# A change to a kernel

A Trainium2 kernel in Tile. Each change is traced through the code before it is run; then its result is given, and at the end why.

## The inputs

From the reference program:

~~~python
D_MODEL = 1024
BATCH = 1
SEQ = 1024
DEPTH = 1
DEC_BATCH = 1
DEC_SEQ = 64
PAST_LEN = 256
CHUNK = 64
GLA_HEADS = 4
GLA_DK = 32
GLA_DV = 64
GLA_RANK = 16
GLA_TAU = 16.0
S5_GROUPS = 16
S5_CH = 16
S5_STATE = 64
S5_DT_MIN = 0.001
S5_DT_MAX = 0.1
FOX_HEADS = 8
FOX_HD = 64
FOX_BIAS_INIT = 4.0
Q_BLOCK = 128
MEM_TOKENS = 256
MEM_HEADS = 4
MEM_HD = 256
D_FF = 2816
CONV_W = 3
LN_EPS = 1e-5
DN_ALPHA = (2 * DEPTH) ** 0.25
DN_BETA = (8 * DEPTH) ** -0.25
GLA_W = GLA_HEADS * GLA_DV
S5_W = S5_GROUPS * S5_CH
FOX_W = FOX_HEADS * FOX_HD
MIX_W = GLA_W + S5_W + FOX_W
IN_SPLITS = (GLA_HEADS * GLA_DK, GLA_HEADS * GLA_DK, GLA_W, GLA_W, GLA_RANK, S5_W, FOX_W, FOX_W, FOX_W, FOX_HEADS)
IN_COL_SCALE = (1.0, 1.0, DN_BETA, 1.0, 1.0, 1.0, 1.0, 1.0, DN_BETA, 1.0)
N_IN = sum(IN_SPLITS)
kernel_name = 'hybrid_gla_s5_fox_streaming_encoder_step'
_first_inputs = setup_inputs
_narrow_inputs = setup_inputs
~~~

The reference program's inputs, by name, type and shape:

~~~text
x_prompt: float32 [1, 1024, 1024]
x_sample: float32 [1, 64, 1024]
mem_prompt: float32 [1, 256, 1024]
state_gla: float32 [1, 1, 4, 32, 64]
state_s5_re: float32 [1, 1, 16, 64]
state_s5_im: float32 [1, 1, 16, 64]
cache_fox_k: float32 [1, 1, 256, 8, 64]
cache_fox_v: float32 [1, 1, 256, 8, 64]
cache_fox_logf: float32 [1, 1, 256, 8]
cache_mem_k: float32 [1, 1, 256, 4, 256]
cache_mem_v: float32 [1, 1, 256, 4, 256]
state_ffn_conv: float32 [1, 1, 2, 5632]
ln_in_g: float32 [1024]
ln_in_b: float32 [1024]
w_in: float32 [1, 1024, 2584]
gla_w_a2: float32 [1, 16, 128]
gla_b_a: float32 [1, 128]
gla_norm_g: float32 [1, 64]
s5_lam_re: float32 [1, 16, 64]
s5_lam_im: float32 [1, 16, 64]
s5_log_dt: float32 [1, 16, 64]
s5_b_re: float32 [1, 16, 64, 16]
s5_b_im: float32 [1, 16, 64, 16]
s5_c_re: float32 [1, 16, 16, 64]
s5_c_im: float32 [1, 16, 16, 64]
s5_d: float32 [1, 256]
s5_w_glu: float32 [1, 256, 256]
s5_b_glu: float32 [1, 256]
fox_b_f: float32 [1, 8]
w_mix_out: float32 [1, 1024, 1024]
ln1_g: float32 [1, 1024]
ln1_b: float32 [1, 1024]
mem_w_q: float32 [1, 1024, 1024]
mem_w_k: float32 [1, 1024, 1024]
mem_w_v: float32 [1, 1024, 1024]
mem_w_o: float32 [1, 1024, 1024]
ln2_g: float32 [1, 1024]
ln2_b: float32 [1, 1024]
ffn_w_up: float32 [1, 1024, 5632]
ffn_conv_w: float32 [1, 3, 5632]
ffn_conv_b: float32 [1, 5632]
ffn_w_down: float32 [1, 2816, 1024]
ln3_g: float32 [1, 1024]
ln3_b: float32 [1, 1024]
~~~

## The kernel

This version passes the check below. Parts that the changes do not touch are left out, as marked.

~~~python
import math
from contextlib import ExitStack
import concourse.bass as bass
import concourse.tile as tile
from concourse import mybir
from concourse._compat import with_exitstack
from concourse.masks import make_identity
F32 = mybir.dt.float32
F32R = mybir.dt.float32r
BF16 = mybir.dt.bfloat16
I32 = mybir.dt.int32
U8 = mybir.dt.uint8
AF = mybir.ActivationFunctionType
ALU = mybir.AluOpType
AX = mybir.AxisListType
ADD, SUB, MUL, MIN, MAX = ALU.add, ALU.subtract, ALU.mult, ALU.min, ALU.max
T = 1088
TP = 1024
NT = 9
KD = 8
DFF = 2816
NF = DFF // 128
EXT = 1092
EPS = 1e-5
ALPHA = 2.0 ** 0.25
MAGIC = 12582912.0
NEG = 1.0e30
def bc(ap, axis, n):
    a = ap.unsqueeze(axis)
    shape = list(a.shape)
    shape[axis] = n
    return a.broadcast_to(shape)
class Arena:
    def __init__(self, ap):
        self.ap = ap
        self.pos = 0
        self.size = ap.shape[1]
    def __call__(self, *dims, parts=None):
        n = 1
        for d in dims:
# ... lines 41 to 43 left out
        self.pos += n
        if parts is not None:
            a = a[0:parts]
        if len(dims) == 1:
            return a
        names = [f"d{i}" for i in range(len(dims))]
        return a.rearrange(f"p ({' '.join(names)}) -> p {' '.join(names)}", **{m: d for m, d in zip(names, dims)})
@with_exitstack
def hybrid_layer(ctx: ExitStack, tc: tile.TileContext, I, O):
    nc = tc.nc
    V, S, G, PE, SY = nc.vector, nc.scalar, nc.gpsimd, nc.tensor, nc.sync
    mem = ctx.enter_context(tc.tile_pool(name="mem", bufs=1))
    psum = ctx.enter_context(tc.tile_pool(name="psum", bufs=1, space=bass.MemoryType.PSUM))
    dram = ctx.enter_context(tc.tile_pool(name="dram", bufs=1, space=bass.MemoryType.DRAM))
    def region(tag, cols, dtype, name):
        return mem.tile([128, cols], dtype, tag=tag, name=name)
    def psd(name="psd"):
        return psum.tile([128, 2, 512], F32, tag="D", name=name, bufs=2)
    def pst(name="pst"):
        return psum.tile([128, 512], F32, tag="T", name=name, bufs=2)
    turn = [0]
    def pse(name="pse", tag=None):
        turn[0] ^= 1
        return psum.tile([128, 512], F32, tag=tag or "EF"[turn[0]], name=name)
    def slot(shape, dtype, name):
        return mem.tile(shape, dtype, tag="sp", name=name, bufs=4)
    def small(shape, name, dtype=F32, bufs=2):
        return mem.tile(shape, dtype, tag=name, name=name, bufs=bufs)
    ident = mem.tile([128, 128], F32, tag="ident", name="ident")
    make_identity(nc, ident)
    identb = mem.tile([128, 128], BF16, tag="identb", name="identb")
    V.tensor_copy(out=identb, in_=ident)
    maskb = mem.tile([128, 128], BF16, tag="maskb", name="maskb")
    G.memset(maskb, 0.0)
    G.affine_select(out=maskb, in_=maskb, pattern=[[-1, 128]], compare_op=ALU.is_ge, fill=NEG, base=0,
                    channel_multiplier=1)
    gmask = mem.tile([128, 128], U8, tag="gmask", name="gmask")
    gmf = mem.tile([128, 128], F32, tag="misc", name="gmf")
    G.memset(gmf, 1.0)
    G.affine_select(out=gmf, in_=gmf, pattern=[[1, 128]], compare_op=ALU.is_ge, fill=0.0, base=0, channel_multiplier=-1)
    G.memset(gmf[0:64, 64:128], 0.0)
    V.tensor_copy(out=gmask, in_=gmf)
    def split_weights(src, n, name, eng=None):
        raw = mem.tile([128, 1024], F32, tag="raw", name=name + "_raw", bufs=2)
        hi = mem.tile([128, 1024], F32R, tag="whi", name=name + "_hi", bufs=4)
        lo = mem.tile([128, 1024], F32R, tag="wlo", name=name + "_lo", bufs=4)
        SY.dma_start(out=raw[:, :n], in_=src)
        S.activation(out=hi[:, :n], in_=raw[:, :n], func=AF.Copy)
        (eng or G).tensor_tensor(out=lo[:, :n], in0=raw[:, :n], in1=hi[:, :n].bitcast(F32), op=SUB)
        return hi, lo
    def rstd_of(v, n, scale, name):
        ve = small([128, n], name + "_ve")
        yi = small([128, n], name + "_yi", I32)
        y = small([128, n], name + "_y")
        t = small([128, n], name + "_t")
        V.tensor_scalar(out=ve, in0=v, scalar1=scale, scalar2=EPS, op0=MUL, op1=ADD)
        V.tensor_scalar(out=yi, in0=ve.bitcast(I32), scalar1=1, scalar2=None, op0=ALU.logical_shift_right)
        V.tensor_scalar(out=y.bitcast(I32), in0=yi, scalar1=-1.0, scalar2=float(0x5F3759DF), op0=MUL, op1=ADD)
        for _ in range(3):
            V.tensor_tensor(out=t, in0=y, in1=y, op=MUL)
            V.scalar_tensor_tensor(out=t, in0=t, scalar=-0.5, in1=ve, op0=MUL, op1=MUL)
            V.scalar_tensor_tensor(out=y, in0=t, scalar=1.5, in1=y, op0=ADD, op1=MUL)
        return y
    def load_ln(g, b):
        t = mem.tile([128, 2, 1024], F32, tag="lnw", name="lnw")
        SY.dma_start(out=t[:, 0, :], in_=g.partition_broadcast(128))
        SY.dma_start(out=t[:, 1, :], in_=b.partition_broadcast(128))
        return t[:, 0, :], t[:, 1, :]
    def layer_norm(x, lnw, split=None, mul=None, acc=None):
        mv = small([128, 2], "ln_mv")
        if acc:
            V.tensor_scalar(out=mv[:, 0:1], in0=acc[0], scalar1=-1.0 / 1024, scalar2=None, op0=MUL)
            S.activation(out=acc[1], in_=x, func=AF.Square, bias=mv[:, 0:1], accum_out=mv[:, 1:2])
        else:
            st = small([128, 2, 6], "ln_st")
            for c in range(2):
                V.bn_stats(out=st[:, c, :], in_=x[:, 512 * c:512 * c + 512])
            V.bn_aggr(out=mv, in_=st)
        if split:
            V.scalar_tensor_tensor(out=x, in0=x, scalar=mv[:, 0:1], in1=lnw[0], op0=SUB, op1=MUL)
        y = rstd_of(mv[:, 1:2], 1, 1.0 / 1024 if acc else 1.0, "ln")
        if split:
            for c in range(2):
                h = slice(512 * c, 512 * c + 512)
                V.scalar_tensor_tensor(out=x[:, h], in0=x[:, h], scalar=y, in1=lnw[1][:, h], op0=MUL, op1=ADD)
                split(h)
            return
        nb = small([128, 1], "ln_nb")
        V.scalar_tensor_tensor(out=nb, in0=mv[:, 0:1], scalar=1.0 if acc else -1.0, in1=y, op0=MUL, op1=MUL)
        S.activation(out=x, in_=x, func=AF.Identity, scale=y, bias=nb)
        c = mul or 0
        if c:
            G.tensor_tensor(out=x[:, 0:c], in0=x[:, 0:c], in1=lnw[0][:, 0:c], op=MUL)
        V.tensor_tensor(out=x[:, c:], in0=x[:, c:], in1=lnw[0][:, c:], op=MUL)
        G.tensor_tensor(out=x, in0=x, in1=lnw[1], op=ADD)
    def to_features(x, hi, lo, pos, m, wide=False):
        both = psd("ps_tr") if wide else None
        for j in range(2):
            v = (both[:, j, :] if wide else pse("ps_tr")).rearrange("p (k c) -> p k c", k=4)
            for k in range(4):
                PE.transpose(v[:, k, :], x[:, 512 * j + 128 * k:512 * j + 128 * k + 128], ident)
            h, l = (t[:, 4 * j:4 * j + 4, pos:pos + m] for t in (hi, lo))
            S.activation(out=h, in_=v[:, :, 0:m], func=AF.Copy)
            V.tensor_tensor(out=l, in0=v[:, :, 0:m], in1=h.bitcast(F32), op=SUB)
    PASSES = ((0, 0), (0, 1), (1, 0))
    def mm3(out, lhs, rhs, start, stop):
        for n, (i, j) in enumerate(PASSES):
            PE.matmul(out, lhsT=lhs[i], rhs=rhs[j], start=start and n == 0, stop=stop and n == 2)
    def mm2(out, stack, w, start, stop):
        for n in ((1, 0) if stop else (0, 1)):
            if n == 0:
                PE.matmul(out, lhsT=stack, rhs=w[0], start=start, stop=stop)
            else:
                PE.matmul(out[0:64], lhsT=stack[:, 0:64], rhs=w[1], start=False, stop=False)
    def proj_features(wt, xs, half):
        w = [u.rearrange("p (k c) -> p k c", k=KD) for u in wt]
        ps = psd("ps_a")
        for k in range(KD):
            for n, (i, j) in enumerate(PASSES):
                for c in range(2):
                    t0 = 544 * half + 272 * c
                    PE.matmul(ps[:, c, 0:272], lhsT=w[i][:, k, :], rhs=xs[j][:, k, t0:t0 + 272],
                              start=k == 0 and n == 0, stop=k == KD - 1 and n == 2)
        return ps
    def token_tile(i):
        return (128 * i, 128) if i < 8 else (TP, 64)
    R1, R2, R3, R4, R5 = "R1", "R2", "R3", "R4", "R5"
    def token_rows(name):
        a, b = region(R4, 5120, F32, name + "a"), region(R5, 4608, F32, name + "b")
        return [a[:, 1024 * i:1024 * i + 1024] for i in range(5)] + [b[:, 1024 * i:1024 * i + 1024] for i in range(4)], b[:, 4096:4608]
# ... lines 174 to 177 left out
    hd = dram.tile([NT * 128, 1024], F32, name="hd")
    def b_weights(name, ncol, kunit):
        return [split_weights(I[name][:, ncol * k0:ncol * min(k0 + kunit, KD)], ncol * (min(k0 + kunit, KD) - k0), "wb")
                for k0 in range(0, KD, kunit)]
    def b_proj(us, ncol, kunit, evac):
        for i in range(NT):
            t0, m = token_tile(i)
            ps = pst("ps_b")
            for k in range(KD):
                c = ncol * (k % kunit)
# ... lines 188 to 198 left out
    def out_rows(o, i):
        return o[0][128 * i:128 * i + 128, :] if i < 8 else o[1]
    def fv_evac(ps, i, t0, m):
        st = slot([128, 512], F32, "fv_st")
        S.activation(out=st[0:m], in_=ps[0:m], func=AF.Copy)
        S.dma_start(out=out_rows(fvo, i), in_=st[0:m])
# ... lines 205 to 209 left out
    def load_mem(i):
        SY.dma_start(out=memx[i], in_=I["mem_prompt"][0, 128 * i:128 * i + 128, :])
    def mem_units(n):
        for _ in range(n):
            j, u = divmod(len(wm), 4)
            wm.append(split_weights(I[("w_mk", "w_mv")[j // 2]][j % 2, :, 1024 * u:1024 * u + 1024], 1024, "wm",
                                    (V, V, G)[len(wm) % 3]))
    def mem_features(i):
        both = psd("ps_tr")
        for j in range(2):
            v = both[:, j, :].rearrange("p (k c) -> p k c", k=4)
            for k in range(4):
                PE.transpose(v[:, k, :], memx[i][:, 512 * j + 128 * k:512 * j + 128 * k + 128], ident)
            h, l = (memT[2 * z + j][:, :, 128 * i:128 * i + 128] for z in range(2))
            S.activation(out=h, in_=v, func=AF.Copy)
            V.tensor_tensor(out=l, in0=v, in1=h.bitcast(F32), op=SUB)
    def mem_half(j):
        pss = [pse("ps_kv") if j % 2 else pst("ps_kv") for _ in range(2)]
        for k in range(KD):
            w = [u.rearrange("p (k c) -> p k c", k=2)[:, k % 2, :] for u in wm[4 * j + k // 2]]
            for i in range(2):
                mm3(pss[i], [memT[2 * z + k // 4][:, k % 4, 128 * i:128 * i + 128] for z in range(2)], w, k == 0, k == KD - 1)
        for i in range(2):
            S.activation(out=spare, in_=pss[i], func=AF.Copy)
            S.dma_start(out=mem_out[j // 2][128 * i:128 * i + 128, 512 * (j % 2):512 * (j % 2) + 512], in_=spare)
    def load_x(i, after=None):
        t0, m = token_tile(i)
        if after is not None:
            G.tensor_copy(out=xr[i][:, 0:1], in_=after[0][:, 0:1].bitcast(F32))
        SY.dma_start(out=xr[i][0:m], in_=I["x_prompt"][0, t0:t0 + m, :] if i < 8 else I["x_sample"][0])
# ... lines 240 to 243 left out
    lnw = load_ln(I["ln_in_g"], I["ln_in_b"])
# ... lines 245 to 257 left out
        S.dma_start(out=hd[128 * i:128 * i + 128, :], in_=xr[i])
# ... lines 259 to 261 left out
        S.activation(out=xst[:, :, z, :], in_=xs[z][:, :, TP:T].bitcast(F32), func=AF.Copy)
# ... lines 263 to 265 left out
    U = g4(16, 137)
    p1s = mem.tile([128, 2048], F32, tag="lnw", name="p1s")
    ln1 = Arena(p1s)
    FG = ln1(NT, 64)
    V.memset(FG, 0.0)
    suD = dram.tile([256, 8, 137], F32, name="suD")
    zD = dram.tile([256, 8, 137], F32, name="zD")
    mixD = dram.tile([512, T], F32, name="mixD")
    FdD = dram.tile([8, TP], F32, name="FdD")
    FsD = dram.tile([8, 320], F32, name="FsD")
    qk = [dram.tile([512, T], F32, name=f"qk{z}") for z in range(4)]
    def a_tiles(src, xs, todo):
        ws = [split_weights(src[i], 1024, "wa") for i, _ in todo]
        for half in range(2):
            for w, (_, evac) in zip(ws, todo):
                evac(proj_features(w, xs, half), half)
    def a_tile(i, evac):
        a_tiles(I["w_a"], xs, [(i, evac)])
    def su_evac(tt):
        st = slot([128, 8, 68], F32, "su_st")
        def f(ps, half):
            nonlocal st
            if half == 1:
# ... lines 289 to 300 left out
    def plain_evac(dst):
        def f(ps, half):
            S.activation(out=dst[:, 544 * half:544 * half + 544].rearrange("p (a n) -> p a n", a=2),
                         in_=ps[:, :, 0:272], func=AF.Copy)
        return f
    def q_evac(p, last=False):
        def st(name):
            if last:
                return mem.tile([128, 2, 272], F32R, tag="raw", name=name, bufs=2)
            return slot([128, 2, 272], F32R, name)
        def f(ps, half):
            sh = st("q_hi")
            sl = st("q_lo")
            S.activation(out=sh, in_=ps[:, :, 0:272], func=AF.Copy, scale=-0.125)
            V.scalar_tensor_tensor(out=sl, in0=ps[:, :, 0:272], scalar=-0.125, in1=sh.bitcast(F32), op0=MUL, op1=SUB)
            for z, s in ((0, sh), (1, sl)):
                S.dma_start(out=qk[z][128 * p:128 * p + 128, 544 * half:544 * half + 544],
                             in_=s.bitcast(F32).rearrange("p a n -> p (a n)"))
        return f
    foxb = ln1(8)
    SY.dma_start(out=foxb, in_=I["fox_b_f"][0].partition_broadcast(128))
    s5_0 = ln1.pos
    def b1_evac(ps, i, t0, m):
        S.activation(out=gv[0:m, i, :], in_=ps[0:m, 0:256], func=AF.Copy)
        V.tensor_tensor(out=FG[0:m, i, 0:8], in0=ps[0:m, 256:264], in1=foxb[0:m], op=ADD)
        V.tensor_copy(out=FG[0:m, i, 32:48], in_=ps[0:m, 264:280])
    def b2_evac(ps, i, t0, m):
        S.activation(out=go[0:m, i, :], in_=ps[0:m, 0:256], func=AF.Copy)
    fko = [O["fox_k_p"].rearrange("a b t h d -> (a b t) (h d)"), O["fox_k_s"].rearrange("a b t h d -> (a b t) (h d)")]
    def fk_evac(ps, i, t0, m):
        st = slot([128, 512], F32, "fk_st")
        if m < 128:
            V.memset(st, 0.0)
        S.activation(out=st[0:m], in_=ps[0:m], func=AF.Copy)
        S.dma_start(out=out_rows(fko, i), in_=st[0:m])
# ... lines 336 to 339 left out
        S.activation(out=hl[:, 0, :, 0:m], in_=pt[:, :, 0:m], func=AF.Copy)
        V.tensor_tensor(out=hl[:, 1, :, 0:m], in0=pt[:, :, 0:m], in1=hl[:, 0, :, 0:m].bitcast(F32), op=SUB)
# ... lines 342 to 346 left out
        SY.dma_start(out=U[16 * (7 - j):16 * (8 - j)], in_=suD.rearrange("(g c) j n -> c j g n", c=16)[:, j])
# ... lines 348 to 350 left out
    SY.dma_start(out=spar, in_=I["s5_par"].rearrange("p (a g) -> p a g", a=4))
    bxy = a3(4, 16, 16)
    SY.dma_start(out=bxy, in_=I["s5_bc"].rearrange("p (a g c) -> p a g c", a=4, g=16))
    BX, BY, CX, CY = (bxy[:, i] for i in range(4))
    lam_re, lam_im, log_dt, h0 = (spar[:, i, :] for i in range(4))
    bbx, bby = a3(16, 16), a3(16, 16)
    DI = a3(16, 16, parts=16)
# ... lines 358 to 366 left out
    SY.dma_start(out=dcol, in_=I["s5_dT"])
    bglu = ln1(2)
    SY.dma_start(out=bglu, in_=I["s5_bg"])
    V.tensor_scalar(out=bglu, in0=bglu, scalar1=0.5, scalar2=None, op0=MUL)
    V.tensor_tensor(out=DI, in0=bc(ident[0:16, 0:16], 1, 16), in1=bc(dcol, 2, 16), op=MUL)
    tmp = Arena(r3[:, q0:q0 + 4000])
    def exp_acc(out, x, n):
        k, r, p, w = tmp(n), tmp(n), tmp(n), tmp(n)
        V.tensor_scalar(out=k, in0=x, scalar1=-87.0, scalar2=88.0, op0=MAX, op1=MIN)
        V.tensor_scalar(out=w, in0=k, scalar1=1.4426950408889634, scalar2=MAGIC, op0=MUL, op1=ADD)
        V.tensor_scalar(out=w, in0=w, scalar1=MAGIC, scalar2=None, op0=SUB)
        V.scalar_tensor_tensor(out=r, in0=w, scalar=-0.693359375, in1=k, op0=MUL, op1=ADD)
        V.scalar_tensor_tensor(out=r, in0=w, scalar=2.12194440e-4, in1=r, op0=MUL, op1=ADD)
        V.tensor_scalar(out=p, in0=r, scalar1=1.9875691500e-4, scalar2=None, op0=MUL)
        for c in (1.3981999507e-3, 8.3334519073e-3, 4.1665795894e-2, 1.6666665459e-1, 5.0000001201e-1, 1.0):
            V.scalar_tensor_tensor(out=p, in0=p, scalar=c, in1=r, op0=ADD, op1=MUL)
        V.tensor_scalar(out=w.bitcast(I32), in0=w, scalar1=127.0, scalar2=8388608.0, op0=ADD, op1=MUL)
        V.scalar_tensor_tensor(out=out, in0=p, scalar=1.0, in1=w, op0=ADD, op1=MUL)
    def sincos(sn, cs, x, n):
        k, r, z, a, b, j, f, d = (tmp(n) for _ in range(8))
        V.tensor_scalar(out=k, in0=x, scalar1=2.0 / math.pi, scalar2=MAGIC, op0=MUL, op1=ADD)
        V.tensor_scalar(out=k, in0=k, scalar1=MAGIC, scalar2=None, op0=SUB)
        V.scalar_tensor_tensor(out=r, in0=k, scalar=-1.5703125, in1=x, op0=MUL, op1=ADD)
        V.scalar_tensor_tensor(out=r, in0=k, scalar=-4.837512969970703125e-4, in1=r, op0=MUL, op1=ADD)
        V.scalar_tensor_tensor(out=r, in0=k, scalar=-7.549789948768648e-8, in1=r, op0=MUL, op1=ADD)
        V.tensor_tensor(out=z, in0=r, in1=r, op=MUL)
        V.tensor_scalar(out=a, in0=z, scalar1=-1.9515295891e-4, scalar2=None, op0=MUL)
        for c in (8.3321608736e-3, -1.6666654611e-1):
            V.scalar_tensor_tensor(out=a, in0=a, scalar=c, in1=z, op0=ADD, op1=MUL)
        V.scalar_tensor_tensor(out=a, in0=a, scalar=1.0, in1=r, op0=ADD, op1=MUL)
        V.tensor_scalar(out=b, in0=z, scalar1=2.443315711809948e-5, scalar2=None, op0=MUL)
        for c in (-1.388731625493765e-3, 4.166664568298827e-2, -0.5):
            V.scalar_tensor_tensor(out=b, in0=b, scalar=c, in1=z, op0=ADD, op1=MUL)
        V.tensor_scalar(out=b, in0=b, scalar1=1.0, scalar2=None, op0=ADD)
        V.tensor_scalar(out=f, in0=k, scalar1=0.25, scalar2=-0.375, op0=MUL, op1=ADD)
        V.tensor_scalar(out=f, in0=f, scalar1=MAGIC, scalar2=None, op0=ADD)
        V.tensor_scalar(out=f, in0=f, scalar1=MAGIC, scalar2=None, op0=SUB)
        V.scalar_tensor_tensor(out=j, in0=f, scalar=-4.0, in1=k, op0=MUL, op1=ADD)
        V.tensor_scalar(out=f, in0=j, scalar1=2.0, scalar2=None, op0=ALU.is_ge)
        V.scalar_tensor_tensor(out=j, in0=f, scalar=-2.0, in1=j, op0=MUL, op1=ADD)
        V.tensor_tensor(out=d, in0=b, in1=a, op=SUB)
        V.tensor_tensor(out=d, in0=d, in1=j, op=MUL)
        V.tensor_tensor(out=a, in0=a, in1=d, op=ADD)
        V.tensor_tensor(out=b, in0=b, in1=d, op=SUB)
        V.tensor_tensor(out=j, in0=j, in1=f, op=SUB)
        V.tensor_tensor(out=j, in0=j, in1=j, op=MUL)
        V.tensor_scalar(out=f, in0=f, scalar1=-2.0, scalar2=1.0, op0=MUL, op1=ADD)
        V.tensor_scalar(out=j, in0=j, scalar1=-2.0, scalar2=1.0, op0=MUL, op1=ADD)
        V.tensor_tensor(out=sn, in0=a, in1=f, op=MUL)
        V.tensor_tensor(out=cs, in0=b, in1=j, op=MUL)
# ... lines 417 to 419 left out
    V.tensor_tensor(out=ang[:, 0:16], in0=lam_im, in1=dt, op=MUL)
    for i in range(1, 9):
        V.tensor_scalar(out=ang[:, 16 * i:16 * i + 16], in0=ang[:, 0:16], scalar1=float(4 << i), scalar2=None, op0=MUL)
    SN, CS = ln1(9, 16), ln1(9, 16)
    sincos(SN.rearrange("p a b -> p (a b)"), CS.rearrange("p a b -> p (a b)"), ang, 144)
    RR = ln1(16)
    lr = tmp(32)
    V.tensor_tensor(out=lr[:, 0:16], in0=lam_re, in1=dt, op=MUL)
    V.tensor_scalar(out=lr[:, 16:32], in0=lr[:, 0:16], scalar1=8.0, scalar2=None, op0=MUL)
    mg = tmp(32)
    exp_acc(mg, lr, 32)
    V.tensor_copy(out=RR, in_=mg[:, 16:32])
    PR, PI = ln1(9, 16), ln1(9, 16)
# ... lines 433 to 472 left out
    FZ = ln1(2, 2, 16)
    V.memset(tTm, 0.0)
    for qd in range(4):
        gs = slice(4 * qd, 4 * qd + 4)
        def pw(t, lo, hi, rev=False):
            a = t[:, lo:hi, gs].rearrange("p m g -> p g m")
            return bc(a, 3, 16)
        def pair(out, alpha, x, beta, y, n):
            w = t1f[:, 0:64 * n].rearrange("p (g m c) -> p g m c", g=4, m=n)
            V.tensor_tensor(out=out, in0=alpha, in1=bc(x[:, gs], 2, n), op=MUL)
            V.tensor_tensor(out=w, in0=beta, in1=bc(y[:, gs], 2, n), op=MUL)
            V.tensor_tensor(out=out, in0=out, in1=w, op=ADD)
# ... lines 485 to 524 left out
        def two(ps):
            return ps[:, 0:274].rearrange("p (b n) -> p b n", b=2)
# ... lines 527 to 555 left out
    perm = mem.tile([128, 128], F32, tag="misc", name="perm")
# ... lines 557 to 597 left out
    GA = u1[0:32]
    KT, QB, BD, SC = a3(4, 2, 128), a3(2, 4, 128), a3(2, 2, 4, 64), a3(2, 4, 128)
    for t in (KT, QB, BD, SC):
        G.memset(t, 0.0)
    def log_sigmoid(x, t, u, l):
        V.scalar_tensor_tensor(out=t, in0=x, scalar=-1.0, in1=x, op0=MUL, op1=MIN)
        S.activation(out=t, in_=t, func=AF.Exp)
        V.tensor_scalar(out=u, in0=t, scalar1=1.0, scalar2=None, op0=ADD)
        S.activation(out=l, in_=u, func=AF.Ln)
        V.scalar_tensor_tensor(out=u, in0=u, scalar=-1.0, in1=t, op0=ADD, op1=SUB)
        V.scalar_tensor_tensor(out=x, in0=x, scalar=0.0, in1=l, op0=MIN, op1=SUB)
        V.tensor_tensor(out=x, in0=x, in1=u, op=ADD)
# ... lines 610 to 613 left out
    FT = p1s[0:8, s5_0:s5_0 + T]
    FS = p1s[0:8, s5_0 + T:s5_0 + T + 320]
# ... lines 616 to 631 left out
    fb0 = mem.tile([128, 2, 1024], F32, tag="lnw", name="fxb")
    for z in range(2):
        SY.dma_start(out=fb0[:, z, :], in_=FdD[z].partition_broadcast(128))
    wa2 = mem.tile([32, 128], F32, tag="misc", name="wa2")
# ... lines 636 to 638 left out
    nrm = mem.tile([128, 64], F32, tag="miscn", name="nrm")
# ... lines 640 to 650 left out
    DC = small([128, 17], "gl_dc", bufs=1)
# ... lines 652 to 660 left out
    ST, OG = a3(19, 64), a3(NT, 256)
    a3.pos = 0
    SQ, OT = a3(512), a3(2, 256)
    V.memset(ST[:, 0, :], 0.0)
    SY.dma_start(out=ST[:, 17, :], in_=I["state_gla"])
    for i0, n in ((0, 4), (4, 4), (8, 1)):
# ... lines 667 to 671 left out
        if m == 128:
            S.activation(out=KT[64:128, 0:n, 1, :], in_=pk[64:128, 0:n, :], func=AF.Copy)
        pd = pse("gl_d").rearrange("p (c e) -> p c e", e=64)
        for r in range(n * m // 64):
            for h in range(4):
                PE.matmul(pd[32 * h:32 * h + 32, r, :], lhsT=KT[:, r // 2, r % 2, 32 * h:32 * h + 32],
                          rhs=gv[:, i0 + r // 2, 64 * h:64 * h + 64], start=True, stop=True)
        for r in range(n * m // 64):
            c = 2 * i0 + r
# ... lines 681 to 684 left out
    def gla_front(i):
        t0, m = token_tile(i)
        ts = slice(t0, t0 + m)
        nch = m // 64
        s0 = 2 * i + (i == 8)
        qb, bd, scm, og = QB[:, i % 2], BD[:, i % 2], SC[:, i % 2], OG[:, i]
        for h in range(4):
            hs = slice(32 * h, 32 * h + 32)
            V.tensor_copy(out=qb[hs, h, 0:m], in_=gq[hs, ts])
            V.tensor_copy(out=bd[hs, 0:nch, h, :], in_=ST[hs, s0:s0 + nch, :])
        sc = pse("gl_s")
        PE.matmul(sc[0:m, 0:4 * m], lhsT=gk[:, ts], rhs=qb[:, :, 0:m], start=True, stop=True)
        V.copy_predicated(out=scm[0:m, :, 0:m], mask=bc(gmask[0:m, 0:m], 1, 4),
                          data=sc[0:m, 0:4 * m].rearrange("p (h l) -> p h l", h=4))
        po = pse("gl_o")
        for r in range(nch):
            PE.matmul(po[64 * r:64 * r + 64, 0:256], lhsT=gq[:, t0 + 64 * r:t0 + 64 * r + 64],
                      rhs=bd[:, r].rearrange("p h e -> p (h e)"), start=True, stop=False)
        for h in range(4):
            PE.matmul(po[0:m, 64 * h:64 * h + 64], lhsT=scm[0:m, h, 0:m], rhs=gv[0:m, i, 64 * h:64 * h + 64],
                      start=False, stop=h == 3)
        if m < 128:
            V.memset(og[64:128], 0.0)
        S.activation(out=og[0:m], in_=po[0:m, 0:256], func=AF.Copy)
    def gla_back(i0):
        n = min(2, NT - i0)
        t0, W = 128 * i0, 256 if n == 2 else 64
        og, gg = OG[:, i0:i0 + n, :], go[:, i0:i0 + n, :]
        sq = SQ[:, 0:256 * n].rearrange("p (i c) -> p i c", i=n)
        S.activation(out=sq, in_=gg, func=AF.Tanh, scale=0.5)
        V.scalar_tensor_tensor(out=gg, in0=sq, scalar=1.0, in1=gg, op0=ADD, op1=MUL)
        gate = gg.rearrange("p i (h e) -> p (i h) e", h=4)
        V.tensor_tensor(out=gate, in0=gate, in1=bc(nrm, 1, 4 * n), op=MUL)
        S.activation(out=sq, in_=og, func=AF.Square)
        ss = small([128, 8], "gl_ss")[:, 0:4 * n]
        V.tensor_reduce(out=ss, in_=sq.rearrange("p i (h e) -> p (i h) e", h=4), axis=AX.X, op=ADD)
        rs = rstd_of(ss, 4 * n, 1.0 / 64, "gl")
        ogv = og.rearrange("p i (h e) -> p (i h) e", h=4)
        V.tensor_tensor(out=ogv, in0=ogv, in1=bc(rs, 2, 64), op=MUL)
        V.tensor_tensor(out=og, in0=og, in1=gg, op=MUL)
        pt = pse("gl_t").rearrange("p (a t) -> p a t", a=2)
        for i in range(n):
            for a in range(2):
                PE.transpose(pt[:, a, 128 * i:128 * i + 128], og[:, i, 128 * a:128 * a + 128], ident)
        S.activation(out=OT[:, :, 0:W], in_=pt[:, :, 0:W], func=AF.Copy)
        S.dma_start(out=mixD.rearrange("(a p) t -> p a t", p=128)[:, 0:2, t0:t0 + W], in_=OT[:, :, 0:W])
    for i in range(NT):
        gla_front(i)
        if i % 2 == 1 and i > 1:
            gla_back(i - 3)
    gla_back(6)
    gla_back(8)
    def fox_tiles(p):
        if p % 2 == 1:
            return [r2[:, s, 0:1024] for s in range(6)]
        sp = [slot([128, 1024], F32R, "fxk") for _ in range(4)]
        if p == 0:
            return sp + [mem.tile([128, 1024], F32R, tag="whi", name="fxk", bufs=4) for _ in range(2)]
        return sp + [r2[:, 6, 0:1024], r2[:, 7, 0:1024]]
    def fox_load(p, t6):
        for z in range(2):
            h = 2 * p + z
            rows = slice(64 * h, 64 * h + 64)
            for dst, a, b in zip(t6[z::2], (qk[0], qk[2], qk[3]), (qk[1], qk[2], qk[3])):
                SY.dma_start(out=dst[0:64].bitcast(F32), in_=a[rows, 0:TP])
                SY.dma_start(out=dst[64:128].bitcast(F32), in_=b[rows, 0:TP])
# ... lines 751 to 754 left out
    fox_load(0, t60)
    a_tile(7, q_evac(3, True))
    mixT = region(R3, KD * EXT, F32, "mixT")[:, :KD * T].rearrange("p (k t) -> p k t", k=KD)
    a4 = Arena(region(R4, 5120, F32, "fxs"))
    a5 = Arena(region(R5, 4608, F32, "fxt"))
    le = a5(16, 64)
    def fox_sample():
        Vc, Vn, KC = a4(2, 512), a4(512), a4(8, 256)
        SF = a5(4, 320)
        q3 = [a5(8, 64) for _ in range(3)]
        PS, PTS = [a4(384), a4(384)], [a5(3, 128), a5(3, 128)]
# ... lines 766 to 781 left out
        for p in range(4):
            P, PT = PS[p % 2], PTS[p % 2]
# ... lines 784 to 814 left out
    for p in range(4):
# ... lines 816 to 820 left out
        QS, KH, KL = t6[0:2], t6[2:4], t6[4:6]
# ... lines 822 to 827 left out
        for i in range(8):
# ... lines 829 to 837 left out
            for z in range(2):
                P = Pr[(2 * i + z) % 4]
# ... lines 840 to 853 left out
                pt = mem.tile([128, 1024], F32, tag="wlo", name="fx_pt", bufs=4).rearrange("p (k c) -> p k c", k=8)
# ... lines 855 to 878 left out
    def res_weights(wname, stage, eng=(None, None)):
        return [split_weights(I[wname][:, 4096 * stage + 1024 * u:4096 * stage + 1024 * u + 1024], 1024, "wo", eng[u // 2])
                for u in range(4)]
    def residual(src, wname, X, ring=None, norm=None, first=None):
        for stage in range(2):
            us = first if first and stage == 0 else res_weights(wname, stage)
            for grp in [[i] for i in range(7)] + [[7, 8]]:
# ... lines 886 to 908 left out
                for i, m, ps, sh, sl, st in ops:
# ... lines 910 to 922 left out
                    if stage == 1:
                        norm(i, m)
    def norm_to(X, lnw, hi, lo, pos):
        def f(i, m, acc=None):
            layer_norm(X[i], lnw, mul=None, acc=acc)
            to_features(X[i], hi, lo, pos(i), m)
        return f
    X = token_rows("X")[0]
# ... lines 931 to 937 left out
    def mq_evac(mt):
        def f(ps, half):
            S.activation(out=qf[:, mt, 544 * half:544 * half + 544].rearrange("p (a n) -> p a n", a=2), in_=ps[:, :, 0:272],
                         func=AF.Copy, scale=1.0 / 16)
        return f
    def q_heads(*hs):
        a_tiles(I["w_mq"], xs, [(2 * h + j, mq_evac(2 * h + j)) for h in hs for j in range(2)])
    def softmax(s, P, m, n):
        nm, l = small([128, 2], "m_nm", bufs=4)[0:m, 0:n], small([128, 2], "m_l", bufs=4)[0:m, 0:n]
        V.tensor_reduce(out=nm, in_=s, axis=AX.X, op=MAX, negate=True)
        for i in range(n):
            S.activation(out=P[:, i], in_=s[:, i], func=AF.Exp, bias=nm[:, i:i + 1], scale=1.0, accum_out=l[:, i:i + 1])
        V.reciprocal(out=l, in_=l)
        V.tensor_tensor(out=P, in0=P, in1=bc(l, 2, 256), op=MUL)
# ... lines 952 to 954 left out
    def prob():
        npb[0] += 1
        return pool4[0][:, 512 * (npb[0] % 2):512 * (npb[0] % 2) + 512].rearrange("p (i c) -> p i c", i=2)
    def mem_kv(h, kT, vv):
        cols = slice(256 * h, 256 * h + 256)
        kv = mem.tile([128, 1024], F32, tag="raw", name="kv_p", bufs=2).rearrange("p (a m c) -> p a m c", a=2, m=2)
# ... lines 961 to 972 left out
    def mem_cache(h, kvs):
        cols = slice(256 * h, 256 * h + 256)
        kvs = kvs.rearrange("p (a m c) -> p a m c", a=2, m=2)
        SY.dma_start(out=kvs[:, 0], in_=I["cache_mkT"][cols].rearrange("(m p) c -> p m c", p=128))
        SY.dma_start(out=kvs[:, 1], in_=I["cache_mv"][:, cols].rearrange("(m p) c -> p m c", p=128))
        caches[h] = kvs
    def mem_sample(h):
# ... lines 980 to 983 left out
        P = prob()
# ... lines 985 to 988 left out
        pts = mem.tile([128, 2, 64], F32, tag="misc", name="ms_pt")
# ... lines 990 to 995 left out
    def mem_attention(h, kT, vv):
        for g in range(4):
# ... lines 998 to 1008 left out
            P = prob()
# ... lines 1010 to 1024 left out
    def kv_slots():
        return [mem.tile([128, 1024], F32R, tag=t, name="m_kv", bufs=4) for t in ("whi", "wlo")]
    q_heads(0, 1)
    kv = [mem_kv(0, *kv_slots())]
    m_p = mem.tile([128, 2, 1024], F32, tag="lnw", name="m_p")
# ... lines 1030 to 1048 left out
    x2l = None
    def norm2(i, m, acc=None):
        nonlocal x2l
        if i == 0:
            x2l = region(R2, KD * EXT, F32R, "x2l").rearrange("p (k t) -> p k t", k=KD)
            lnw2.append(load_ln(I["ln2_g"][0], I["ln2_b"][0]))
            for t in (x2h, x2l):
                for c in (0, TP + 2):
                    G.memset(t[:, :, c:c + 2].bitcast(F32), 0.0)
        norm_to(X, lnw2[0], x2h, x2l, lambda i: 128 * i + 2 if i < 8 else TP + 4)(i, m, acc)
    x2h = region(R1, KD * EXT, F32R, "x2h").rearrange("p (k t) -> p k t", k=KD)
    residual(oT, "w_mo", X, ring, norm2, wo)
    NM = 2 * NF
    cst = Arena(mem.tile([128, 2048], F32, tag="lnw", name="ffp"))
    fp, fix, cv = cst(6, NM), cst(NM, 2), cst(2, 2, NM)
    SY.dma_start(out=fp, in_=I["ffn_par"].rearrange("p (a m) -> p a m", a=6))
    cw = [fp[:, j] for j in range(3)]
# ... lines 1066 to 1072 left out
    def up_mm(out, w, c0, n):
        for k in range(KD):
            for q, (i, j) in enumerate(PASSES):
                for a, c in enumerate(c0):
                    PE.matmul(out[:, a, 0:n], lhsT=w[i][:, k, :], rhs=x2[j][:, k, c:c + n],
                              start=k == 0 and q == 0, stop=k == KD - 1 and q == 2)
    def conv(out, ps, n, m):
        S.activation(out=out, in_=ps[:, :, 2:2 + n], func=AF.Identity, scale=cw[2][:, m:m + 1], bias=cb[:, m:m + 1])
        for j in (1, 0):
            V.scalar_tensor_tensor(out=out, in0=ps[:, :, j:j + n], scalar=cw[j][:, m:m + 1], in1=out, op0=MUL, op1=ADD)
    def up(f):
        y2 = slot([128, 2, 322], F32, "y2")
        ms = (f, f + NF)
        ws = [[u.rearrange("p (k c) -> p k c", k=KD) for u in split_weights(I["w_up"][m], 1024, "wu")] for m in ms]
        y = []
        for w, m in zip(ws, ms):
            ps = psd("ps_u")
            up_mm(ps, w, (0, 384), 386)
            y.append(slot([128, 2, 384], F32, "y01"))
            conv(y[-1], ps, 384, m)
        for z, (w, m) in enumerate(zip(ws, ms)):
            p2 = pst("ps_u2").unsqueeze(1)
            up_mm(p2, w, (768,), 324)
            conv(y2[:, z:z + 1, :], p2, 322, m)
            V.tensor_tensor(out=y2[:, z, 258:260], in0=y2[:, z, 258:260], in1=fix[:, m, :], op=ADD)
            S.activation(out=cv[:, :, :, m], in_=p2[:, 0, 256:388].rearrange("p (a b) -> p a b", a=2)[:, :, 0:2], func=AF.Copy)
        hs = hb[:, f % 4]
        hm, ht = hs[:, 0:2 * TP].rearrange("p (z t) -> p z t", z=2), hs[:, 2 * TP:2 * TP + 128].rearrange("p (z t) -> p z t", z=2)
        for ya, yg, parts in ((y[0].rearrange("p a n -> p (a n)"), y[1].rearrange("p a n -> p (a n)"), ((hm[:, :, 0:768], 0, 768),)),
                              (y2[:, 0, :], y2[:, 1, :], ((hm[:, :, 768:TP], 0, 256), (ht, 258, 64)))):
            S.activation(out=ya, in_=ya, func=AF.Gelu_apprx_tanh)
            V.tensor_tensor(out=ya, in0=ya, in1=yg, op=MUL)
            for dst, c, n in parts:
                S.activation(out=dst[:, 0], in_=ya[:, c:c + n], func=AF.Copy)
                G.tensor_tensor(out=dst[:, 1], in0=ya[:, c:c + n], in1=dst[:, 0].bitcast(F32), op=SUB)
    ORDER = (0, 8, 1, 2, 3, 4, 5, 6, 7)
    def down(f0, nf, first):
        ws = [split_weights(I["w_dn"][128 * f:128 * f + 128, :], 1024, "wd") for f in range(f0, f0 + nf)]
        for i in ORDER:
            t0, m = token_tile(i)
            for half in range(2):
                ps = pse("ps_d")
                cs = slice(512 * half, 512 * half + 512)
                for j in range(nf):
                    hs = hb[:, (f0 + j) % 4]
                    w = [u[:, cs] for u in ws[j]]
                    if i < 8:
                        mm3(ps, [hs[:, TP * z + t0:TP * z + t0 + 128] for z in range(2)], w, j == 0, j == nf - 1)
                    else:
                        mm2(ps, hs[:, 2 * TP:2 * TP + 128], w, j == 0, j == nf - 1)
                x = X[i][0:m, cs]
                if first:
                    V.scalar_tensor_tensor(out=x, in0=x, scalar=ALPHA, in1=ps[0:m], op0=MUL, op1=ADD)
                else:
                    V.tensor_tensor(out=x, in0=x, in1=ps[0:m], op=ADD)
                if i == 8:
                    V.tensor_tensor(out=x, in0=x, in1=ps[64:128], op=ADD)
    for f in range(NF):
        up(f)
        if f % 2 == 0 and 2 <= f < NF - 3:
            down(f - 2, 2, f == 2)
    down(NF - 4, 4, False)
    for z, n in enumerate(("p", "s")):
        ps = pse("cv_t")
        PE.transpose(ps[0:2 * NM, 0:128], cv[:, z].rearrange("p r m -> p (r m)"), ident)
        st = cst(128, parts=2 * NM)
        S.activation(out=st, in_=ps[0:2 * NM, 0:128], func=AF.Copy)
        SY.dma_start(out=O["ffn_conv_" + n].rearrange("a b r (m c) -> (a b r m) c", c=128), in_=st)
    lnw = [mem.tile([128, 1024], F32, tag="raw", name="ln3", bufs=2) for _ in range(2)]
    for t, n in zip(lnw, ("ln3_g", "ln3_b")):
        SY.dma_start(out=t, in_=I[n][0].partition_broadcast(128))
    for i in ORDER:
        out = O["hp"][0, 128 * i:128 * i + 128, :] if i < 8 else O["hs"][0]
        m = 128 if i < 8 else 64
        if i in (6, 7):
            layer_norm(X[i], lnw, lambda h: SY.dma_start(out=out[:, h], in_=X[i][0:m, h]))
        else:
            layer_norm(X[i], lnw, mul=512 if i < 6 or i == 8 else 0)
            SY.dma_start(out=out, in_=X[i][0:m])
_OUTS = [
    ("hp", (1, 1024, 1024)), ("hs", (1, 64, 1024)), ("gla_p", (1, 1, 4, 32, 64)), ("s5_re_p", (1, 1, 16, 64)),
    ("s5_im_p", (1, 1, 16, 64)), ("fox_k_p", (1, 1, 1024, 8, 64)), ("fox_v_p", (1, 1, 1024, 8, 64)),
    ("fox_logf_p", (1, 1, 1024, 8)), ("ffn_conv_p", (1, 1, 2, 5632)), ("mem_k_p", (1, 1, 256, 4, 256)),
    ("mem_v_p", (1, 1, 256, 4, 256)), ("gla_s", (1, 1, 4, 32, 64)), ("s5_re_s", (1, 1, 16, 64)),
    ("s5_im_s", (1, 1, 16, 64)), ("fox_k_s", (1, 1, 64, 8, 64)), ("fox_v_s", (1, 1, 64, 8, 64)),
    ("fox_logf_s", (1, 1, 64, 8)), ("ffn_conv_s", (1, 1, 2, 5632)),
]
def layout(x):
    import numpy as np
    def tiles(w):
        k, n = w.shape
        return w.reshape(k // 128, 128, n // 128, 128).transpose(2, 1, 0, 3).reshape(n // 128, 128, k)
    def rows(w):
        k, n = w.shape
        return w.reshape(k // 128, 128, n).transpose(1, 0, 2).reshape(128, (k // 128) * n)
    def halves(w):
        return np.stack([rows(w[:, 0:512]), rows(w[:, 512:1024])])
    w = x["w_in"][0]
    a = {}
    for n in ("x_prompt", "x_sample", "mem_prompt", "ln_in_g", "ln_in_b", "fox_b_f", "ln1_g", "ln1_b", "ln2_g", "ln2_b",
              "ln3_g", "ln3_b", "gla_norm_g"):
        a[n] = x[n]
    a["w_a"] = tiles(np.concatenate([w[:, 784:1040], w[:, 0:256], w[:, 1040:1552]], axis=1))
# ... lines 1176 to 1181 left out
    def two(u, v):
        return np.concatenate([u, v], axis=0)
    def pg(n):
        return x[n][0].T
    def pgc(n):
        v = x[n][0]
        return (v.transpose(1, 0, 2) if v.shape[1] == 64 else v.transpose(2, 0, 1)).reshape(64, 256)
    br, bi, cr, ci = (pgc(n) for n in ("s5_b_re", "s5_b_im", "s5_c_re", "s5_c_im"))
    a["s5_bc"] = np.concatenate([two(br, bi), two(bi, br), two(cr, ci), two(ci, cr)], axis=1)
    a["s5_par"] = np.concatenate([two(pg(n), pg(n)) for n in ("s5_lam_re", "s5_lam_im", "s5_log_dt")]
                                 + [two(x["state_s5_re"][0, 0].T, x["state_s5_im"][0, 0].T)], axis=1)
    a["cache_fk"] = np.tile(x["cache_fox_k"][0, 0].transpose(2, 1, 0).reshape(64, 2048), (2, 1))
# ... lines 1194 to 1212 left out
def kernel(**inputs):
    import numpy as np
    import concourse.bacc as bacc
    from concourse.bass_utils import run_bass_kernel_spmd
    arrays = layout({k: np.asarray(v) for k, v in inputs.items()})
    nc = bacc.Bacc("TRN2", target_bir_lowering=False, num_devices=1)
    I = {k: nc.dram_tensor("in_" + k, v.shape, mybir.dt.from_np(v.dtype), kind="ExternalInput").ap() for k, v in arrays.items()}
    O = {k: nc.dram_tensor("out_" + k, s, F32, kind="ExternalOutput").ap() for k, s in _OUTS}
    with tile.TileContext(nc, schedule_with_timeline_sim=True) as tc:
        hybrid_layer(tc, I, O)
    r = run_bass_kernel_spmd(nc, [{"in_" + k: v for k, v in arrays.items()}], core_ids=[0])
    return tuple(r.results[0]["out_" + k] for k, _ in _OUTS)
~~~

## The check

Each version is built for the chip and then run in the instruction-level simulator with its race detector on. The run must end, and the outputs must be finite and agree with the reference within bounds. A version can fail by a data race, a semaphore race, a deadlock, NaN or inf, wrong values, a read of memory that it has not written, or a refusal by the build. The simulator fills memory that was never written with NaN and refuses most reads of bytes that still belong to an earlier tile. Tile gives a tile its slot at its first write; tiles of one tag take their slots in the order in which the code first writes them, while other ready work may be reordered; a deadlock over slots is found when the kernel is built. The race detector takes semaphore waits and drains, with what follows from them, as order. Queue order serves between TensorE's matmuls and transposes, except in the row-tile case below; on another engine it does not order a compute instruction's write after an earlier compute instruction's read, whatever the distance. It also counts as data races, when nothing orders them, two engines on one PSUM bank and 32-partition quadrant, reads included; two matmuls from different row tiles of one tiling mode into one bank and quadrant; and two Pool instructions in which different Q7 cores both read or both write the same 16 partitions, the cores being counted from each operand's start partition. A wait on an engine's compute instruction covers its earlier compute instructions. Most reads of SBUF or PSUM bytes last written under another tensor's name are refused, padding included.

## Change 1, to the kernel above

~~~diff
--- before.py
+++ after.py
@@ -83,6 +83,8 @@
     G.affine_select(out=gmf, in_=gmf, pattern=[[1, 128]], compare_op=ALU.is_ge, fill=0.0, base=0, channel_multiplier=-1)
     G.memset(gmf[0:64, 64:128], 0.0)
     V.tensor_copy(out=gmask, in_=gmf)
+    mhalf = mem.tile([128, 8], F32, tag="mhalf", name="mhalf")
+    G.memset(mhalf, -0.5)
     def split_weights(src, n, name, eng=None):
         raw = mem.tile([128, 1024], F32, tag="raw", name=name + "_raw", bufs=2)
         hi = mem.tile([128, 1024], F32R, tag="whi", name=name + "_hi", bufs=4)
@@ -91,51 +93,62 @@
         S.activation(out=hi[:, :n], in_=raw[:, :n], func=AF.Copy)
         (eng or G).tensor_tensor(out=lo[:, :n], in0=raw[:, :n], in1=hi[:, :n].bitcast(F32), op=SUB)
         return hi, lo
-    def rstd_of(v, n, scale, name):
-        ve = small([128, n], name + "_ve")
-        yi = small([128, n], name + "_yi", I32)
-        y = small([128, n], name + "_y")
-        t = small([128, n], name + "_t")
-        V.tensor_scalar(out=ve, in0=v, scalar1=scale, scalar2=EPS, op0=MUL, op1=ADD)
-        V.tensor_scalar(out=yi, in0=ve.bitcast(I32), scalar1=1, scalar2=None, op0=ALU.logical_shift_right)
-        V.tensor_scalar(out=y.bitcast(I32), in0=yi, scalar1=-1.0, scalar2=float(0x5F3759DF), op0=MUL, op1=ADD)
-        for _ in range(3):
-            V.tensor_tensor(out=t, in0=y, in1=y, op=MUL)
-            V.scalar_tensor_tensor(out=t, in0=t, scalar=-0.5, in1=ve, op0=MUL, op1=MUL)
-            V.scalar_tensor_tensor(out=y, in0=t, scalar=1.5, in1=y, op0=ADD, op1=MUL)
+    def rstd_of(v, n, name):
+        y = small([128, n], name + "_y")[0:v.shape[0]]
+        G.tensor_scalar(out=y, in0=v, scalar1=EPS, scalar2=None, op0=ADD)
+        G.tensor_tensor(out=y, in0=y, in1=mhalf[0:v.shape[0], 0:n], op=ALU.pow)
         return y
     def load_ln(g, b):
         t = mem.tile([128, 2, 1024], F32, tag="lnw", name="lnw")
         SY.dma_start(out=t[:, 0, :], in_=g.partition_broadcast(128))
         SY.dma_start(out=t[:, 1, :], in_=b.partition_broadcast(128))
         return t[:, 0, :], t[:, 1, :]
-    def layer_norm(x, lnw, split=None, mul=None, acc=None):
+    def mean_var(x, acc):
         mv = small([128, 2], "ln_mv")
         if acc:
-            V.tensor_scalar(out=mv[:, 0:1], in0=acc[0], scalar1=-1.0 / 1024, scalar2=None, op0=MUL)
-            S.activation(out=acc[1], in_=x, func=AF.Square, bias=mv[:, 0:1], accum_out=mv[:, 1:2])
+            V.tensor_scalar(out=mv[:, 0:1], in0=acc[0], scalar1=-1.0 / 32768, scalar2=None, op0=MUL)
+            S.activation(out=acc[1], in_=x, func=AF.Square, scale=1.0 / 32, bias=mv[:, 0:1], accum_out=mv[:, 1:2])
         else:
             st = small([128, 2, 6], "ln_st")
             for c in range(2):
                 V.bn_stats(out=st[:, c, :], in_=x[:, 512 * c:512 * c + 512])
             V.bn_aggr(out=mv, in_=st)
-        if split:
-            V.scalar_tensor_tensor(out=x, in0=x, scalar=mv[:, 0:1], in1=lnw[0], op0=SUB, op1=MUL)
-        y = rstd_of(mv[:, 1:2], 1, 1.0 / 1024 if acc else 1.0, "ln")
-        if split:
-            for c in range(2):
-                h = slice(512 * c, 512 * c + 512)
-                V.scalar_tensor_tensor(out=x[:, h], in0=x[:, h], scalar=y, in1=lnw[1][:, h], op0=MUL, op1=ADD)
-                split(h)
-            return
+        return mv
+    def layer_norm(x, lnw, mul=None, acc=None):
+        mv = mean_var(x, acc)
+        y = rstd_of(mv[:, 1:2], 1, "ln")
         nb = small([128, 1], "ln_nb")
-        V.scalar_tensor_tensor(out=nb, in0=mv[:, 0:1], scalar=1.0 if acc else -1.0, in1=y, op0=MUL, op1=MUL)
+        G.tensor_scalar(out=nb, in0=mv[:, 0:1], scalar1=y, scalar2=32.0 if acc else -1.0, op0=MUL, op1=MUL)
         S.activation(out=x, in_=x, func=AF.Identity, scale=y, bias=nb)
         c = mul or 0
         if c:
             G.tensor_tensor(out=x[:, 0:c], in0=x[:, 0:c], in1=lnw[0][:, 0:c], op=MUL)
         V.tensor_tensor(out=x[:, c:], in0=x[:, c:], in1=lnw[0][:, c:], op=MUL)
         G.tensor_tensor(out=x, in0=x, in1=lnw[1], op=ADD)
+    def last_norm(x, lnw, store, sums=None, st=None):
+        m = x.shape[0]
+        mv = small([128, 2], "ln_mv")[0:m]
+        if sums is not None:
+            sm, mu = small([128, 1], "ln_sm")[0:m], small([128, 1], "ln_mu")[0:m]
+            V.tensor_tensor(out=sm, in0=sums[:, 0:1], in1=sums[:, 1:2], op=ADD)
+            V.tensor_scalar(out=mv[:, 0:1], in0=sm, scalar1=-1.0 / 32768, scalar2=None, op0=MUL)
+            sq = slot([128, 1024], F32, "ln_sq")[0:m]
+            S.activation(out=sq, in_=x, func=AF.Square, scale=1.0 / 32, bias=mv[:, 0:1], accum_out=mv[:, 1:2])
+            V.tensor_scalar(out=mu, in0=sm, scalar1=1.0 / 1024, scalar2=None, op0=MUL)
+        else:
+            V.bn_aggr(out=mv, in_=st)
+            mu = mv[:, 0:1]
+        y = rstd_of(mv[:, 1:2], 1, "ln")
+        for c in range(2):
+            h = slice(512 * c, 512 * c + 512)
+            V.scalar_tensor_tensor(out=x[:, h], in0=x[:, h], scalar=mu, in1=lnw[0][0:m, h], op0=SUB, op1=MUL)
+        for c in range(2):
+            h = slice(512 * c, 512 * c + 512)
+            V.scalar_tensor_tensor(out=x[:, h], in0=x[:, h], scalar=y, in1=lnw[1][0:m, h], op0=MUL, op1=ADD)
+            if st is not None:
+                store(h)
+        if st is None:
+            store(slice(0, 1024))
     def to_features(x, hi, lo, pos, m, wide=False):
         both = psd("ps_tr") if wide else None
         for j in range(2):
@@ -715,10 +728,10 @@
         V.scalar_tensor_tensor(out=gg, in0=sq, scalar=1.0, in1=gg, op0=ADD, op1=MUL)
         gate = gg.rearrange("p i (h e) -> p (i h) e", h=4)
         V.tensor_tensor(out=gate, in0=gate, in1=bc(nrm, 1, 4 * n), op=MUL)
-        S.activation(out=sq, in_=og, func=AF.Square)
+        S.activation(out=sq, in_=og, func=AF.Square, scale=0.125)
         ss = small([128, 8], "gl_ss")[:, 0:4 * n]
         V.tensor_reduce(out=ss, in_=sq.rearrange("p i (h e) -> p (i h) e", h=4), axis=AX.X, op=ADD)
-        rs = rstd_of(ss, 4 * n, 1.0 / 64, "gl")
+        rs = rstd_of(ss, 4 * n, "gl")
         ogv = og.rearrange("p i (h e) -> p (i h) e", h=4)
         V.tensor_tensor(out=ogv, in0=ogv, in1=bc(rs, 2, 64), op=MUL)
         V.tensor_tensor(out=og, in0=og, in1=gg, op=MUL)
@@ -1106,10 +1119,26 @@
                 S.activation(out=dst[:, 0], in_=ya[:, c:c + n], func=AF.Copy)
                 G.tensor_tensor(out=dst[:, 1], in0=ya[:, c:c + n], in1=dst[:, 0].bitcast(F32), op=SUB)
     ORDER = (0, 8, 1, 2, 3, 4, 5, 6, 7)
-    def down(f0, nf, first):
+    def conv_states():
+        for z, n in enumerate(("p", "s")):
+            ps = pst("cv_t")
+            PE.transpose(ps[0:2 * NM, 0:128], cv[:, z].rearrange("p r m -> p (r m)"), ident)
+            st = cst(128, parts=2 * NM)
+            S.activation(out=st, in_=ps[0:2 * NM, 0:128], func=AF.Copy)
+            SY.dma_start(out=O["ffn_conv_" + n].rearrange("a b r (m c) -> (a b r m) c", c=128), in_=st)
+    def down(f0, nf, first, last=False):
         ws = [split_weights(I["w_dn"][128 * f:128 * f + 128, :], 1024, "wd") for f in range(f0, f0 + nf)]
+        if last:
+            lnw = [mem.tile([128, 1024], F32, tag="raw", name="ln3", bufs=2) for _ in range(2)]
+            for t, n in zip(lnw, ("ln3_g", "ln3_b")):
+                SY.dma_start(out=t, in_=I[n][0].partition_broadcast(128))
         for i in ORDER:
             t0, m = token_tile(i)
+            sums = st = None
+            if last and i == ORDER[-1]:
+                st = small([128, 2, 6], "ln_st")
+            elif last:
+                sums = small([128, 2], "ln_sums")[0:m]
             for half in range(2):
                 ps = pse("ps_d")
                 cs = slice(512 * half, 512 * half + 512)
@@ -1121,34 +1150,27 @@
                     else:
                         mm2(ps, hs[:, 2 * TP:2 * TP + 128], w, j == 0, j == nf - 1)
                 x = X[i][0:m, cs]
-                if first:
-                    V.scalar_tensor_tensor(out=x, in0=x, scalar=ALPHA, in1=ps[0:m], op0=MUL, op1=ADD)
-                else:
-                    V.tensor_tensor(out=x, in0=x, in1=ps[0:m], op=ADD)
-                if i == 8:
-                    V.tensor_tensor(out=x, in0=x, in1=ps[64:128], op=ADD)
+                adds = [ps[0:m]] + ([ps[64:128]] if i == 8 else [])
+                for n, p in enumerate(adds):
+                    if first and n == 0:
+                        V.scalar_tensor_tensor(out=x, in0=x, scalar=ALPHA, in1=p, op0=MUL, op1=ADD)
+                    elif sums is not None and n == len(adds) - 1:
+                        V.tensor_tensor_reduce(out=x, in0=x, in1=p, scale=1.0, scalar=0.0, op0=ADD, op1=ADD,
+                                               accum_out=sums[:, half:half + 1])
+                    else:
+                        V.tensor_tensor(out=x, in0=x, in1=p, op=ADD)
+                if st is not None:
+                    V.bn_stats(out=st[:, half, :], in_=x)
+            if last:
+                out = O["hp"][0, 128 * i:128 * i + 128, :] if i < 8 else O["hs"][0]
+                last_norm(X[i][0:m], lnw, lambda h: SY.dma_start(out=out[:, h], in_=X[i][0:m, h]), sums, st)
+                if i == 1:
+                    conv_states()
     for f in range(NF):
         up(f)
         if f % 2 == 0 and 2 <= f < NF - 3:
             down(f - 2, 2, f == 2)
-    down(NF - 4, 4, False)
-    for z, n in enumerate(("p", "s")):
-        ps = pse("cv_t")
-        PE.transpose(ps[0:2 * NM, 0:128], cv[:, z].rearrange("p r m -> p (r m)"), ident)
-        st = cst(128, parts=2 * NM)
-        S.activation(out=st, in_=ps[0:2 * NM, 0:128], func=AF.Copy)
-        SY.dma_start(out=O["ffn_conv_" + n].rearrange("a b r (m c) -> (a b r m) c", c=128), in_=st)
-    lnw = [mem.tile([128, 1024], F32, tag="raw", name="ln3", bufs=2) for _ in range(2)]
-    for t, n in zip(lnw, ("ln3_g", "ln3_b")):
-        SY.dma_start(out=t, in_=I[n][0].partition_broadcast(128))
-    for i in ORDER:
-        out = O["hp"][0, 128 * i:128 * i + 128, :] if i < 8 else O["hs"][0]
-        m = 128 if i < 8 else 64
-        if i in (6, 7):
-            layer_norm(X[i], lnw, lambda h: SY.dma_start(out=out[:, h], in_=X[i][0:m, h]))
-        else:
-            layer_norm(X[i], lnw, mul=512 if i < 6 or i == 8 else 0)
-            SY.dma_start(out=out, in_=X[i][0:m])
+    down(NF - 4, 4, False, True)
 _OUTS = [
     ("hp", (1, 1024, 1024)), ("hs", (1, 64, 1024)), ("gla_p", (1, 1, 4, 32, 64)), ("s5_re_p", (1, 1, 16, 64)),
     ("s5_im_p", (1, 1, 16, 64)), ("fox_k_p", (1, 1, 1024, 8, 64)), ("fox_v_p", (1, 1, 1024, 8, 64)),
~~~

### Trace

1. Hunks in order.
- Adds `mhalf`, [128, 8] F32, its own tag, filled with -0.5 by Pool.
- `rstd_of` becomes two Pool instructions on tag `ln_y` or `gl_y`; the `_ve`, `_yi` and `_t` tags go.
- `layer_norm` loses `split`; `mean_var` is split out; the `acc` scaling changes; `nb` moves to Pool.
- `last_norm` is new: tags `ln_mv`, `ln_sm`, `ln_mu`, `sp`, `ln_y`.
- The GLA square takes `scale=0.125`.
- `conv_states` moves into `down`, with PSUM tag "T" in place of "E"/"F".
- `down(last=True)` takes two "raw" tiles for `ln3`, gathers `sums` or `st`, and calls `last_norm`.
- The old tail loop goes.

2. `mhalf` is read as `mhalf[0:v.shape[0], 0:n]`. Who writes it, and is it wide enough? `G.memset(mhalf, -0.5)` covers all 128 x 8, before any use in program order. `ss` has `4 * n` columns with n at most 2, so 8; layer norm passes 1. `gl_y` is 8 wide for pairs and 4 for the last tile. Widths fit.

3. Are the Pool operations legal? Pool may not touch PSUM. `v` is `mv[:, 1:2]` or `ss`, `y` and `mhalf` are SBUF, and `nb` reads `mv` and `y`, all SBUF. All operands start at partition 0, also for the 64-row tile, so each Q7 core serves the same 16 partitions in both instructions. The add into `y` and the pow in place on `y` are a read after write that Tile tracks. The Trainium skill does not list the ALU operations of a Pool `tensor_tensor`, so `ALU.pow` there is residual build risk. The power of an fp32 value with exponent -0.5 is a general two-input elementwise operation, and no printed constraint conflicts with it.

4. Can pow see a negative or zero base? Its base is variance plus EPS. `bn_aggr` gives a nonnegative variance, and the other path sums squares. Rows must be written: layer norm over 128 rows in `norm_to` reads the same `X` rows as before. In GLA with m = 64, `V.memset(og[64:128], 0.0)` makes the rest zero; base = 1e-5, finite.

5. Scale check, `acc` path. `mv0 = -sum/32768 = -mean/32`. Square of `x/32 - mean/32` summed over 1024 is sum of (x-mean)^2/1024, the variance. `nb = mv0 * y * 32 = -mean*y`; without acc, `mean*y*-1`. Both agree with the old form. GLA: (og/8)^2 = og^2/64, and the reduction gives the mean over 64. Values are preserved, with EPS added after scaling as before.

6. Does any caller still pass `split` or the old `rstd_of` signature? Printed callers: `norm_to` uses `mul=None, acc=acc`, GLA uses `rstd_of(ss, 4 * n, "gl")`, and `layer_norm` and `last_norm` use `rstd_of(mv[:, 1:2], 1, "ln")`. The tail callers are deleted. Calls in unprinted lines are untouched by the diff and are not judged.

7. `down` with last: f0 = 18, nf = 4. Four `split_weights` use four "raw" tiles over two slots, each released after its hi and lo are made. Then two `ln3` tiles take the two slots and hold them to the end. Does anything later request "raw"? `up(21)` precedes `down(18, 4, ...)`, and nothing in the loop calls `split_weights`. For their slots the `ln3` DMAs wait for readers of the old raw tiles (ScalarE copy, Pool subtract), which need `whi`/`wlo` slots; four `wd` tiles fill four slots once the earlier `wu` and `wd` tiles have been read by matmuls. No cycle arises.

8. First trip, i = 0: `sums` [128, 2]; `adds = [ps[0:128]]`; half 0 runs `tensor_tensor_reduce` with in0 SBUF and in1 PSUM, writing `sums[:, 0:1]`, and half 1 writes column 1. One PSUM tensor input respects the VectorE limit in the Trainium skill's PSUM page. Op0 ADD, scale 1.0, op1 ADD from 0.0 gives the row sum of the new x. Is `sums` fully written before `sm`? Both halves come first; yes.

9. Trip i = 8 (second): m = 64, `adds = [ps[0:64], ps[64:128]]`. n = 0 takes the plain add, since `len(adds) - 1` is 1; n = 1 takes the reduce with in1 on partitions 64 to 127 and output on 0 to 63. The two inputs are in different memories, so the two-SBUF quadrant hang condition does not arise; the old code added `ps[64:128]` to `x` with the same placement. `sums` is sliced to 64 rows, matching `accum_out`. `last_norm` keeps everything at `[0:m]`, so rows 64 to 127 of `mv` stay unread.

10. Last trip, i = 7: `st` [128, 2, 6]; each half adds and then `bn_stats` over 512 columns writes `st[:, half, :]`; `bn_aggr` then gives mean and variance. `mu = mv[:, 0:1]` is the positive mean, subtracted by SUB. In the other path `mu = sm/1024`, also positive. Two STT rounds give ((x-mu)*g)*y+b. The store of each half follows that half's write; with `st` None one store covers 0:1024 after both. The old loop's output writes are all replaced: nine tiles, each once, and `hs` receives 64 rows.

11. `sq = slot(...)`, tag `sp`, four slots. It is 1024 F32, no larger than `fxk` in the same tag, so the slots do not grow. Its only access is ScalarE's write, with no reader; the release follows that write. Earlier `y01` and `y2` tiles release after `up`. Small tags have two slots each: `ln_mv`, `ln_y`, `ln_sm`, `ln_mu`, `ln_sums`; each iteration's first writes follow the order of the code, and readers finish without needing a later tile. Could `ln_sums` of trip k+2 block trip k? It waits on trip k's `sm` add, which depends on trip k's own matmuls and on earlier work. That chain moves forward only.

12. `conv_states` runs after i = 1, the third trip. `cv` is written by all 22 `up` calls before it. `ps` of tag "T" last served `ps_u2`, whose readers `conv` and the `cv` copy are finished by dependencies. `cst` use: 264 + 88 + 176 + 2 x 128 = 784 of 2048 columns. Transpose output is 88 x 128 within one bank. `lnw` in `down` is a local list on tag "raw" and does not disturb `cst`, which holds tag "lnw".

13. Python names: `for n, p in enumerate(adds)` shadows nothing used later, and the lambdas over `out` and `i` are called inside the same trip. Space falls: six small double-buffered tags go, and two such tags plus `mhalf` come.

14. Forecast: no failing line turned up in the arithmetic, ordering or slot chains. The riskiest new access is the accumulated `sums`, closed by the two `accum_out=sums[:, half:half+1]` writes before `V.tensor_tensor(out=sm, ...)`. The remaining doubt is a build refusal of pow on Pool or of `tensor_tensor_reduce`. A pass is the likelier result.

Verdict before the run: it passes the check (chance of passing: 82 in 100).

### Result

The version passed the check. It also gave the right result on a Trainium2 chip.

## Why change 1 passed

A near version was refused by the build:

~~~text
AssertionError: tensor_scalar on nc.gpsimd: op0=add and op1=pow must each be one of bypass, add, subtract, mult, max, min, is_equal, is_gt, is_ge, is_le, is_lt, the Pool engine's TENSOR_SCALAR op set (neuron-cc: NCC_IXCG966 "Instruction engine check failed (Pool)"; a bit-vector op pair is a Vector-engine-only form there, NCC_IBIR766). not_equal and the bit-vector ops run on nc.vector.tensor_scalar; divide, pow, mod and abs_max on neither engine's tensor_scalar
  line 1241, in kernel: hybrid_layer(tc, I, O)
  line 267, in hybrid_layer: layer_norm(xr[i], lnw)
  line 116, in layer_norm: y = rstd_of(mv[:, 1:2], 1, "ln")
[cut]
~~~

From that version to this one:

~~~diff
--- before.py
+++ after.py
@@ -84,4 +84,6 @@
     G.memset(gmf[0:64, 64:128], 0.0)
     V.tensor_copy(out=gmask, in_=gmf)
+    mhalf = mem.tile([128, 8], F32, tag="mhalf", name="mhalf")
+    G.memset(mhalf, -0.5)
     def split_weights(src, n, name, eng=None):
         raw = mem.tile([128, 1024], F32, tag="raw", name=name + "_raw", bufs=2)
@@ -94,5 +96,6 @@
     def rstd_of(v, n, name):
         y = small([128, n], name + "_y")[0:v.shape[0]]
-        G.tensor_scalar(out=y, in0=v, scalar1=EPS, scalar2=-0.5, op0=ADD, op1=ALU.pow)
+        G.tensor_scalar(out=y, in0=v, scalar1=EPS, scalar2=None, op0=ADD)
+        G.tensor_tensor(out=y, in0=y, in1=mhalf[0:v.shape[0], 0:n], op=ALU.pow)
         return y
     def load_ln(g, b):
~~~

The likeliest place to break was the new power on Pool in `rstd_of`. It holds because the power is a two-tensor instruction: `G.tensor_tensor(out=y, in0=y, in1=mhalf[0:v.shape[0], 0:n], op=ALU.pow)`, with the exponent written by `G.memset(mhalf, -0.5)`. The `tensor_scalar` before it keeps only `op0=ADD`, which is in the allowed set.

The near version put both into one instruction, `scalar2=-0.5, op0=ADD, op1=ALU.pow`. The build refused it: "op0=add and op1=pow must each be one of" a list without pow, reached through `rstd_of(mv[:, 1:2], 1, "ln")`. The message adds that pow runs on "neither engine's tensor_scalar". That rule comes from the message. That Pool's `tensor_tensor` takes pow is shown by this version's build and chip run.

The operands also fit. `mhalf` has 8 columns and `n` is at most 4 * 2 = 8. Everything read is SBUF, starting at partition 0. The base is a mean of squares or a variance plus `EPS`, so it stays positive.

The trace in hindsight. Step 3 decided it: it singled out `ALU.pow` in a Pool `tensor_tensor` and kept it as build risk, but closed it only with a guess, "a general two-input elementwise operation". The final step called `sums` the riskiest new access but still named pow on Pool as a remaining doubt; the near version failed at pow, in the `tensor_scalar` form. Recounted: 8 columns, f0 = 18, six double-buffered tags out and two in plus `mhalf`, and 264 + 88 + 176 + 256 = 784. That last sum covers only the printed `cst` calls; lines after `cw` are left out. The pass settles both open doubts, pow on Pool `tensor_tensor` and `tensor_tensor_reduce`, and the chip gave the right result.

To carry over. When an elementwise step moves to Pool, check each ALU operation against the set allowed for that instruction form: pow is refused in `tensor_scalar` but was accepted in `tensor_tensor` with a constant tile as exponent.
